# A change to a kernel

A Trainium2 kernel in Tile. Each change is traced through the code before it is run; then its result is given, and at the end why.

## The inputs

From the reference program:

~~~python
D_MODEL = 1024
BATCH = 1
SEQ = 1024
DEPTH = 1
MEM_LEN = 256
BRANCH_WIDTH = 512
N_BRANCHES = 5
GDN_HEADS = 4
GDN_HEAD_DIM = 128
GDN_CONV = 4
GDN_CHUNK = 64
CONF_WIDTH = 31
SWA_Q_HEADS = 8
SWA_KV_HEADS = 2
SWA_HEAD_DIM = 64
WINDOW = 128
REL_BUCKETS = 32
REL_MAX_DIST = 128
LRU_BLOCKS = 8
LRU_BLOCK_W = BRANCH_WIDTH // LRU_BLOCKS
LRU_CONV = 4
LRU_C = 8.0
XATTN_HEADS = 4
XATTN_HEAD_DIM = BRANCH_WIDTH // XATTN_HEADS
NORM_EPS = 1e-6
SPLIT_SIZES = (3 * BRANCH_WIDTH, BRANCH_WIDTH, GDN_HEADS, GDN_HEADS,
               2 * BRANCH_WIDTH, BRANCH_WIDTH,
               SWA_Q_HEADS * SWA_HEAD_DIM, 2 * SWA_KV_HEADS * SWA_HEAD_DIM, BRANCH_WIDTH,
               BRANCH_WIDTH, BRANCH_WIDTH,
               XATTN_HEADS * XATTN_HEAD_DIM, BRANCH_WIDTH,
               N_BRANCHES * D_MODEL)
IN_COLS = sum(SPLIT_SIZES)
_first_inputs = first_inputs
DEPTH_2 = 2
HEAD_DIM = 128
EPS = 1e-6
ROPE_THETA = 500000.0
ROT_DIM = HEAD_DIM // 4
N_MEM = 256
def setup_inputs(seed=0):
    out = dict(first_inputs(seed))
    for name, value in second_inputs(seed + 1).items():
        if name != "x":
            out[name + "_2"] = value
    return out
def setup_inputs(seed=0):
    import zlib
    import numpy as np
    out = dict(_drawn_inputs(seed))
    spreads = {}
    factors = {}
    for name, (base, spread) in spreads.items():
        noise = np.random.default_rng([zlib.crc32(name.encode()), seed]).standard_normal(out[name].shape)
        drawn = base * np.exp(spread * noise) if base else spread * noise
        out[name] = __import__('jax').numpy.asarray(drawn.astype(out[name].dtype))
    for name, factor in factors.items():
        out[name] = (out[name] * factor).astype(out[name].dtype)
    return out
~~~

## The kernel

This version passes the check below. Parts that the changes do not touch are left out, as marked.

~~~python
import math
from contextlib import ExitStack, contextmanager
from itertools import islice
import numpy as np
import concourse.bass as bass
import concourse.tile as tile
from concourse import mybir
from concourse._compat import with_exitstack
F32 = mybir.dt.float32
R32 = mybir.dt.float32r
I32 = mybir.dt.int32
AF = mybir.ActivationFunctionType
OP = mybir.AluOpType
# ... lines 14 to 23 left out
def _cols_block1():
# ... lines 25 to 44 left out
    put("gates", range(6920, 12040))
    return np.array(seq), o
_COLS, CH = _cols_block1()
# ... lines 48 to 102 left out
    same = (i[:, None] // 64) == (i[None, :] // 64)
# ... lines 104 to 132 left out
def layout(i):
    i = {k: np.asarray(v) for k, v in i.items()}
    w_in = i["w_in"][0]
    br = i["w_br"][0].copy()
    br[2] = br[2][_PAIR]
    a = {
        "x": i["x"][0], "mem": i["mem"][0], "mem2": i["mem_2"][0],
        "w_in": _chunks(w_in[:, _COLS]),
        "w_ab": np.ascontiguousarray(w_in[:, 2048:2056].reshape(8, 128, 8).transpose(1, 0, 2)),
# ... lines 142 to 149 left out
        "odd_w_in": _chunks(np.delete(i["odd_w_in_2"][0], np.s_[1024:2048], 1)),
        "odd_w_v": _row_parts(i["odd_w_in_2"][0][:, 1024:2048]),
        "odd_w_out": i["odd_w_out_2"][0],
        "w_pool": np.ascontiguousarray(i["even_w_pool_2"][0].transpose(1, 0, 2)),
        "ws": np.ascontiguousarray(i["odd_w_s_2"][0].transpose(2, 0, 1)),
# ... lines 155 to 161 left out
def weave(*gens, rates=()):
    live = [[0.0, i, g, rates[i] if i < len(rates) else 1.0] for i, g in enumerate(gens)]
    while live:
        e = min(live)
        try:
            c = next(e[2])
        except StopIteration:
            live.remove(e)
            continue
        e[0] += c / e[3]
        yield c / len(live)
def chain(*gens):
    for g in gens:
        yield from g
def run(gen):
    for _ in gen:
        pass
NRES = CO["onehot"][0]
class Kernel:
    def __init__(self, ctx, tc, I, O):
        self.ctx, self.tc, self.nc, self.I, self.O = ctx, tc, tc.nc, I, O
# ... lines 183 to 185 left out
        self.wp = pool("wp", 2)
        self.up = pool("up", 40)
        self.sp = pool("sp", 2)
        self.pj = pool("pj", 3, space=PSUM)
        self.ps = pool("ps", 5, space=PSUM)
        self.dp = pool("dp", 1, space=DRAM)
        self.ux = None
# ... lines 193 to 202 left out
        nc, I = self.nc, self.I
# ... lines 204 to 211 left out
    def B(self, ch):
        return self.prm[:, ch:ch + 1]
    def HB(self, ch):
        return self.hprm[:, ch:ch + 1]
    def u(self, name="u", dt=F32):
        return self.up.tile([128, 512], dt, name=name, tag="u")
    def x(self, name="x", dt=F32):
        return self.ux.tile([128, 512], dt, name=name, tag="x") if self.ux else self.u(name, dt)
    @contextmanager
    def phase(self, wide=1056, **pools):
        with ExitStack() as ctx:
            self.ux = None
            for n, b in pools.items():
                p = ctx.enter_context(self.tc.tile_pool(name=n, bufs=1 if n == "y" else b, reuse_waits="tile"))
                if n == "y":
                    self.y = p.tile([128, b, 1024], F32, name="ybig")
                else:
                    setattr(self, n, p)
            self.wide = wide
            yield
    def big(self, name="w4", n=1024, dt=F32):
        t = self.w4.tile([128, self.wide], dt, name=name, tag="w4")
        return t[:, :n]
    def pjt(self):
        return self.pj.tile([128, 512], F32, name="pj", tag="pj")
    def pst(self):
        return self.ps.tile([128, 512], F32, name="ps", tag="ps")
    def dram(self, name, shape):
        return self.dp.tile(list(shape), F32, name=name, tag=name)
    def small(self, name, n, bufs=2):
        return self.sp.tile([128, n], F32, name=name, tag=name, bufs=bufs)
    def rsqrt(self, out, v, n):
        V = self.nc.vector
# ... lines 245 to 247 left out
        V.tensor_scalar(y.bitcast(I32), v.bitcast(I32), 1, None, op0=OP.arith_shift_right)
# ... lines 249 to 254 left out
        V = self.nc.vector
# ... lines 256 to 262 left out
        V.tensor_scalar(yi, a.bitcast(I32), 1, None, op0=OP.arith_shift_right)
# ... lines 264 to 267 left out
    def split(self, hi, lo, src, scale=1.0, eng=None):
# ... lines 269 to 277 left out
        raw = self.wp.tile([128, 1024], F32, name="raw", tag="raw")[:, :n]
# ... lines 279 to 282 left out
            hi = self.wp.tile([128, 1024], R32, name="whi", tag="whi")[:, :n]
            lo = self.wp.tile([128, 1024], R32, name="wlo", tag="wlo")[:, :n]
        self.split(hi, lo, raw, eng=nc.gpsimd)
        return hi, lo
    def mm3(self, o, w, xs, h, kc):
# ... lines 288 to 290 left out
        for k in range(kc):
            xh, xl = xs[k][0][h], xs[k][1][h]
            sl = slice(k * 128, (k + 1) * 128)
            for p, (a, b) in enumerate(((hi, xh), (hi, xl), (lo, xh))):
# ... lines 295 to 301 left out
    def proj(self, ap, xs, use, kc=8):
        yield from self.turn()
        w = self.first.pop(ap.offset, None) if ap.tensor.name == self.I["w_in"].tensor.name else None
        w = w or self.load_w(ap, kc * 128)
        for h in range(2):
            p = self.pjt()
            yield from self.mm3(p, w, xs, h, kc)
            use(h, p)
        self.busy = False
    def proj_rows(self, w, xs, rows):
        nc = self.nc
        for c in range(w.shape[0]):
            yield from self.turn()
            ws = [self.load_w(w[c, kk], big=c % 2 == 1) for kk in range(2)]
            for t2 in range(4):
                p = self.pjt()
                for j in range(2):
                    o = p[:, j * 256:(j + 1) * 256]
                    h, sl = t2 // 2, slice((t2 % 2 * 2 + j) * 128, (t2 % 2 * 2 + j + 1) * 128)
                    for k in range(8):
                        wh, wl = (x[:, k % 4 * 256:(k % 4 + 1) * 256] for x in ws[k // 4])
                        xh, xl = xs[k][0][h][:, sl], xs[k][1][h][:, sl]
                        for n, (a, b) in enumerate(((xh, wh), (xl, wh), (xh, wl))):
                            nc.tensor.matmul(o, a, b, start=k == 0 and n == 0, stop=k == 7 and n == 2)
                        if k % 4 == 3:
                            yield 1.3
                r = self.x("v_row")
                nc.scalar.activation(r, p, AF.Copy)
                nc.sync.dma_start(rows[2 * t2:2 * t2 + 2, :, c * 256:(c + 1) * 256].rearrange("t p d -> p t d"),
                                  r.rearrange("p (t d) -> p t d", t=2))
            self.busy = False
    def row_ss(self, ss, src, scale=1.0):
        junk = self.sp.tile([128, 1024], mybir.dt.bfloat16, name="junk", tag="junk", bufs=1)
        self.nc.scalar.activation(junk[:, :src.shape[-1]], src, AF.Square, scale=scale, accum_out=ss)
    def rstd(self, out, ss, n, dim, scale=1.0):
        v = self.small("rstd_v", 64)[:, :n]
        self.nc.vector.tensor_scalar(v, ss, scale / dim, EPS, op0=OP.mult, op1=OP.add)
        self.rsqrt(out, v, n)
    def rows_to_h(self, rows, g, xs, half):
        nc = self.nc
        for k in range(8):
            p = self.pst()
            for t in range(4):
                nc.tensor.transpose(p[:, t * 128:(t + 1) * 128], rows[t][:, k * 128:(k + 1) * 128], self.ident)
# ... lines 346 to 349 left out
    def norm_x(self, src, g, first):
        nc = self.nc
        xs = [([], []) for _ in range(8)]
        rows = [self.big("xrow") for _ in range(8)]
        ss8, r8 = self.small("ss8", 8, bufs=1), self.small("r8", 8, bufs=1)
        def fetch(*ts):
            for t in ts:
                nc.sync.dma_start(rows[t], src[t * 128:(t + 1) * 128, :])
# ... lines 358 to 365 left out
        for half in range(2):
            if half == 0:
                ps = [self.pst() for _ in range(5)] + [self.pjt() for _ in range(3)]
            for t in range(4):
                x = rows[half * 4 + t]
# ... lines 371 to 377 left out
            if half:
                self.rows_to_h(rows[4:], g, xs, half)
# ... lines 380 to 386 left out
    def mem_norm(self, src, g, xs, tile, part):
        nc = self.nc
        rows = []
        ss, pr, r = self.small("ssm", 2), self.small("ssp", 4), self.small("rm", 2)
        for t in range(2):
            row = [tile() for _ in range(2)]
# ... lines 393 to 396 left out
            rows.append(row)
        self.rstd(r, ss, 2, 1024)
        for t in range(2):
            for h in range(2):
                nc.vector.tensor_scalar(rows[t][h], rows[t][h], r[:, t:t + 1], None, op0=OP.mult)
        yield 1.0
        for k in range(0, 8, 2):
            p = self.pst()
            hi, lo = part(), part()
            for j in range(2):
                for t in range(2):
                    nc.tensor.transpose(p[:, j * 256 + t * 128:j * 256 + (t + 1) * 128],
                                        rows[t][k // 4][:, (k % 4 + j) * 128:(k % 4 + j + 1) * 128], self.ident)
                sl = slice(j * 256, (j + 1) * 256)
# ... lines 411 to 413 left out
    def mem_kv(self, xs, ws):
        nc = self.nc
        for name, w in ws.items():
            out = self.dram(name, (4, 128, 512))
            self.kv[name] = out
# ... lines 419 to 441 left out
    def mem_attn_head(self, q, kv, h, out):
        nc = self.nc
        V, A, T = nc.vector, nc.scalar, nc.tensor
        t = self.x("ma_kv")
        nc.sync.dma_start(t, kv[h])
# ... lines 447 to 453 left out
        for g in range(4):
            den, mx, rd = (self.small(f"ma_{n}", 2, bufs=3) for n in ("den", "mx", "rd"))
            p = self.pst()
            for j in range(2):
                sl = slice((g % 2 * 2 + j) * 128, (g % 2 * 2 + j + 1) * 128)
                for n, (o, a, b) in enumerate(mm(p[:, j * 256:(j + 1) * 256], [x[:, sl] for x in q[g // 2]],
# ... lines 460 to 464 left out
            for j in range(2):
                A.activation(e[:, j * 256:(j + 1) * 256], p[:, j * 256:(j + 1) * 256], AF.Exp, scale=sc,
                             bias=mx[:, j:j + 1], accum_out=den[:, j:j + 1])
# ... lines 468 to 481 left out
            for m in range(2):
                sv, sp = slice(256 + m * 128, 256 + (m + 1) * 128), slice(m * 256, (m + 1) * 256)
                for n, (o, a, b) in enumerate(mm(po[:, (g % 2) * 256:(g % 2 + 1) * 256], (kvh[:, sv], kvl[:, sv]),
                                                 [x[:, sp] for x in pT])):
                    T.matmul(o, a, b, start=m == 0 and n == 0, stop=m == 1 and n == 2)
            if g % 2:
                sl = slice((g // 2) * 512, (g // 2 + 1) * 512)
                V.tensor_tensor(out[:, sl], out[:, sl], po, op=OP.mult)
            yield 1.5
    def gate_z(self, zap, xs, o, y, bias=None):
        nc = self.nc
        def use(h, z):
            sl = slice(h * 512, (h + 1) * 512)
            t, w = self.x("zt"), self.x("zw")
            if bias is None:
                nc.scalar.activation(t, z, AF.Tanh, scale=0.5)
                nc.vector.tensor_tensor(w, z, o[:, sl], op=OP.mult)
            else:
                nc.scalar.activation(t, z, AF.Tanh, scale=0.5, bias=self.HB(bias))
                nc.vector.scalar_tensor_tensor(w, z, self.B(bias), o[:, sl], op0=OP.add, op1=OP.mult)
            nc.vector.scalar_tensor_tensor(y[:, sl], t, 1.0, w, op0=OP.add, op1=OP.mult)
        yield from self.proj(zap, xs, use)
    def silu2(self, zap, xs, out, bias=None):
        nc = self.nc
        def use(h, z):
            sl = slice(h * 512, (h + 1) * 512)
            t = self.x("zt")
            if bias is None:
                nc.scalar.activation(t, z, AF.Tanh, scale=0.5)
            else:
                nc.scalar.activation(t, z, AF.Tanh, scale=0.5, bias=self.HB(bias))
                nc.scalar.activation(out[:, sl], z, AF.Identity, bias=self.B(bias))
            nc.vector.scalar_tensor_tensor(out[:, sl], t, 1.0, z if bias is None else out[:, sl], op0=OP.add,
                                           op1=OP.mult)
        yield from self.proj(zap, xs, use)
    def evac(self, dst, ch=None, scale=1.0):
        def use(h, p):
            d = dst[:, h * 512:(h + 1) * 512]
            if ch is None:
                self.nc.scalar.activation(d, p, AF.Copy, scale=scale)
            elif scale == 1.0:
                self.nc.scalar.activation(d, p, AF.Identity, bias=self.B(ch))
            else:
                assert scale == 0.5
                self.nc.scalar.activation(d, p, AF.Identity, scale=scale, bias=self.HB(ch))
        return use
    def evac_split(self, ch=None):
        nc = self.nc
        q = [(t[:, :512], t[:, 512:]) for t in (self.big("q_hl", dt=R32) for _ in range(2))]
        def use(h, p):
            hi, lo = q[h]
            if ch is None:
                self.split(hi, lo, p)
                return
            nc.scalar.activation(hi, p, AF.Identity, bias=self.B(ch))
            nc.vector.scalar_tensor_tensor(lo, p, self.B(ch), hi.bitcast(F32), op0=OP.add, op1=OP.subtract)
        return q, use
    def branch_e(self, xs, name, ys):
        nc = self.nc
        mkv = self.kv[name]
        W_ = self.I["w_in"]
        prev = None
        for h in range(5):
            gens = []
            if h < 4:
                o = self.big("eo")
                cq, cz = CH["e_q"] + h, CH["e_z"] + h
                q, use = self.evac_split(cq)
                gens.append(chain(self.proj(W_[cq], xs, use), self.silu2(W_[cz], xs, o, cz)))
            if prev is not None:
                gens.append(self.mem_attn_head(prev[0], mkv, h - 1, prev[1]))
            yield from weave(*gens, rates=(1.0, 0.501))
# ... lines 554 to 557 left out
        V, nc = self.nc.vector, self.nc
# ... lines 559 to 561 left out
        V.tensor_tensor(a, a, x, op=OP.min)
        nc.scalar.activation(e, a, AF.Exp)
        V.tensor_scalar(z, e, 2.0, None, op0=OP.add)
        V.reciprocal(z, z)
        V.tensor_tensor(z, z, e, op=OP.mult)
        V.tensor_tensor(q, z, z, op=OP.mult)
# ... lines 568 to 570 left out
        V.scalar_tensor_tensor(a, a, 2.0, z, op0=OP.add, op1=OP.mult)
        V.scalar_tensor_tensor(out, x, 0.0, a, op0=OP.max, op1=OP.add)
    def conv(self, out, src, taps, w, bias=None):
        V = self.nc.vector
        if bias is None:
            V.tensor_scalar(out, src[:, :1024], w[:, 0:1], None, op0=OP.mult)
        else:
            V.tensor_scalar(out, src[:, :1024], w[:, 0:1], bias, op0=OP.mult, op1=OP.add)
# ... lines 579 to 581 left out
    def branch_d(self, xs, ys):
        nc = self.nc
        V, A = nc.vector, nc.scalar
        W_ = self.I["w_in"]
# ... lines 586 to 594 left out
        def rec(c, cb, y):
            w = self.x("d_w")
            nc.gpsimd.memset(w[:, :256], 0.0)
            for n, name in enumerate(("d_w_a", "d_w_x")):
# ... lines 599 to 604 left out
            for h in range(2):
                sl = slice(h * 512, (h + 1) * 512)
# ... lines 607 to 610 left out
                A.activation(t, pr, AF.Tanh, scale=0.5, bias=hb[:, c:c + 1])
                A.activation(b, pi, AF.Tanh, scale=0.5, bias=hb[:, 4 + c:5 + c])
                A.activation(a, t, AF.Exp, scale=hc[:, c:c + 1], bias=hc[:, c:c + 1])
                A.activation(th, t, AF.Tanh, scale=hc[:, 4 + c:5 + c], bias=hc[:, 4 + c:5 + c])
# ... lines 615 to 638 left out
    def branch_b_conv(self, xs, rows):
        nc = self.nc
        A, T = nc.scalar, nc.tensor
        V = nc.vector
        W_ = self.I["w_in"]
# ... lines 644 to 657 left out
        for c in range(5):
            gens = []
            if c < 4:
# ... lines 661 to 663 left out
                def use(h, p, buf=buf, cb_=cb_):
                    t = self.x("b_t")
                    A.activation(t, p, AF.Tanh, scale=0.5, bias=self.HB(cb_))
                    sl = slice(30 + h * 512, 30 + (h + 1) * 512)
                    V.scalar_tensor_tensor(buf[:, sl], t, 1.0, buf[:, sl], op0=OP.add, op1=OP.mult)
# ... lines 669 to 674 left out
    def branch_b(self, xs):
        nc = self.nc
        V, A = nc.vector, nc.scalar
# ... lines 678 to 686 left out
        for half in range(2):
            rows = []
            for j in range(4):
                t = half * 4 + j
                if j % 2 == 0:
                    pair = self.big("b_row")
# ... lines 693 to 723 left out
    def branch_c(self, xs, ys):
        nc = self.nc
        V, A, T = nc.vector, nc.scalar, nc.tensor
        W_ = self.I["w_in"]
# ... lines 728 to 758 left out
        def attn(j, q, o):
# ... lines 760 to 762 left out
            for bp in range(4):
# ... lines 764 to 784 left out
                for hh in range(2):
                    hd = j + 4 * hh
                    A.activation(es[:, 2 * hh:2 * hh + 2], nm[:, 2 * hh:2 * hh + 2], AF.Exp,
                                 bias=self.P("c_sinks", hd))
# ... lines 789 to 838 left out
    def gsm(self, name, n, bufs=2):
        return self.gp.tile([128, n], F32, name=name, tag=name, bufs=bufs)
    def a_gates(self, xs):
        nc = self.nc
        V, A, T = nc.vector, nc.scalar, nc.tensor
        raw = self.big("a_wab")
# ... lines 845 to 849 left out
        for h in range(2):
            p = self.pjt()
            yield from self.mm3(p, (hi, lo), xs, h, 8)
            A.activation(ab[:8, h * 512:(h + 1) * 512], p[:8], AF.Identity, bias=self.P("b_ab")[:8])
# ... lines 854 to 861 left out
        A.activation(bv, ba[:, 0:4], AF.Tanh, scale=0.5)
        V.tensor_scalar(beta, beta, 0.5, 0.5, op0=OP.mult, op1=OP.add)
# ... lines 864 to 877 left out
        for n, c in enumerate(("ubd", "blk", "e0", "e1")):
# ... lines 879 to 890 left out
        dbt = self.dram("a_bt", (32, 128))
# ... lines 892 to 896 left out
    def a_qkv(self, xs):
        nc = self.nc
        V, A, T = nc.vector, nc.scalar, nc.tensor
        self.a_fm = self.dram("a_fm", (4, 2, 128, 1024))
        self.a_rows = self.dram("a_rows", (4, 128, 2, 1024))
        ss = self.gsm("a_ss", 64, bufs=1)
        def post(h, w, cb):
# ... lines 904 to 906 left out
            for hf in range(2):
                sl = slice(hf * 512, (hf + 1) * 512)
                t = self.u("a_t")
                A.activation(t, y[:, sl], AF.Tanh, scale=0.5)
# ... lines 911 to 928 left out
        for n in range(13):
# ... lines 930 to 932 left out
            if n < 12:
                h, w = divmod(n, 3)
                ch = CH["a_qkv"] + w * 4 + h
                cb = self.big("a_cb", 1027)
                nc.gpsimd.memset(cb[:, :3], 0.0)
                gens.append(self.proj(self.I["w_in"][ch], xs, self.evac(cb[:, 3:], ch)))
            if prev is not None:
                gens.append(post(*prev))
            yield from weave(*gens, rates=(1.0, 1.201))
            prev = (h, w, cb)
        r = self.gsm("a_rq", 64, bufs=1)
        V.tensor_scalar(ss, ss, EPS, None, op0=OP.add)
# ... lines 945 to 956 left out
        self.a_sc = self.dram("a_sc", (4, 4, 1024))
# ... lines 958 to 967 left out
    def a_stage1(self):
        nc = self.nc
        V, A, T, P = nc.vector, nc.scalar, nc.tensor, nc.gpsimd
        G = self.ag["G"]
        self.a_ll = self.dram("a_ll", (4, 128, 1024))
        self.a_rec = self.dram("a_rec", (4, 128, 2, 1024))
        self.a_sys = self.dram("a_sys", (32, 4, 32, 32))
        for h in range(4):
            ll = self.big("a_ll")
            for hf in range(2):
                sl = slice(hf * 512, (hf + 1) * 512)
# ... lines 979 to 981 left out
                for n, t in enumerate((sk, sq, qd, dt)):
# ... lines 983 to 987 left out
                for j in range(4):
                    ts = slice(j * 128, (j + 1) * 128)
# ... lines 990 to 995 left out
                for x, p in ((k, pk), (q, pq)):
                    for j in range(4):
                        ts = slice(j * 128, (j + 1) * 128)
# ... lines 999 to 1005 left out
            for b in range(4):
                r = slice(b * 32, (b + 1) * 32)
# ... lines 1008 to 1010 left out
    def a_solve(self):
        nc = self.nc
        V = nc.vector
        L = self.big("a_L")
        nc.sync.dma_start(L, self.a_sys.rearrange("u b j i -> (u b) (j i)"))
        nb = self.ag["nb"]
        Lv = L.rearrange("p (j i) -> p j i", j=32)
# ... lines 1018 to 1031 left out
        self.a_T = self.dram("a_T", (2, 32, 4, 32, 32))
        for n, x in enumerate((X, XT)):
            nc.sync.dma_start(self.a_T[n].rearrange("u b i c -> (u b) (i c)"), x)
        yield 2.0
    def a_head(self, h, y):
        nc = self.nc
        V, A, T, P = nc.vector, nc.scalar, nc.tensor, nc.gpsimd
# ... lines 1039 to 1048 left out
        for t in range(8):
            c = h * 8 + t
            col = slice(c, c + 1)
            ts = slice(t * 128, (t + 1) * 128)
            kv = self.g128("a_in", 2)
            nc.sync.dma_start(kv.rearrange("p (w d) -> p w d", w=2), self.a_rows[h, :, :, ts])
# ... lines 1055 to 1068 left out
            P.tensor_scalar(kb, kv[:, :128], s["kb"][:, col], None, op0=OP.mult)
            P.tensor_scalar(kd, kv[:, :128], s["kd"][:, col], None, op0=OP.mult)
            P.tensor_scalar(vb, kv[:, 128:], s["vb"][:, col], None, op0=OP.mult)
# ... lines 1072 to 1085 left out
            for x in range(2):
                r, q = slice(x * 64, (x + 1) * 64), slice((1 - x) * 64, (2 - x) * 64)
                cs = slice(x * 128, (x + 1) * 128)
# ... lines 1089 to 1106 left out
        for hf in range(2):
# ... lines 1108 to 1111 left out
            sl = slice(hf * 512, (hf + 1) * 512)
            V.scalar_tensor_tensor(y[:, sl], p, self.P("a_norm_g"), y[:, sl], op0=OP.mult, op1=OP.mult)
        yield 1.0
    def branch_a(self, xs, ys):
# ... lines 1116 to 1118 left out
        for h in range(5):
            gens = []
            if h < 4:
                y = self.big("a_oo")
                gens.append(self.silu2(self.I["w_in"][CH["a_z"] + h], xs, y, CH["a_z"] + h))
            gens.append(self.a_head(h - 1, prev) if prev is not None else self.a_solve())
            yield from weave(*gens, rates=(1.0, 0.933))
# ... lines 1126 to 1128 left out
    def gate_plain(self, xs, ch, gt):
        def use(h, p):
            t = self.u("g_t")
            self.nc.scalar.activation(t, p, AF.Tanh, scale=0.5, bias=self.HB(CH["gates"] + ch))
            self.nc.sync.dma_start(gt[ch][:, h * 512:(h + 1) * 512], t)
        yield from self.proj(self.I["w_in"][CH["gates"] + ch], xs, use)
    def combine(self, xs, T):
        nc = self.nc
        V, A = nc.vector, nc.scalar
        for k in range(4):
            m = [self.big("t_f") for _ in range(2)]
            t = [m[0][:, :512], m[1][:, :512], m[0][:, 512:], m[1][:, 512:]]
            f11, f21 = self.pst(), self.pst()
            for f, i, j in ((f11, 0, 0), (t[2], 0, 1), (t[1], 1, 1), (f21, 1, 0)):
                hi, lo = (xs[4 * i + k][n][j].bitcast(F32) for n in range(2))
                V.tensor_tensor(f, hi, lo, op=OP.add)
            V.tensor_tensor(t[0], t[2], f11, op=OP.subtract)
            V.tensor_tensor(t[2], t[1], t[2], op=OP.subtract)
            V.tensor_tensor(t[1], t[1], t[0], op=OP.subtract)
            V.tensor_tensor(t[3], f21, t[1], op=OP.subtract)
            for n in (0, 2, 1, 3):
                hi, lo = self.x("t_hi", R32), self.x("t_lo", R32)
# ... lines 1151 to 1163 stand in the diff
        l0 = self.wp.tile([128, 1024], R32, name="wlo", tag="wlo")
# ... lines 1165 to 1172 stand in the diff
                                      (s4, raw[0][:, R], s2, OP.subtract, hb, lb, R)):
            V.tensor_tensor(o, x, y, op=op)
            self.split(h[:, sl], l[:, sl], o, eng=G)
# ... lines 1176 to 1182 stand in the diff
        def mm(o, a, b):
            hi, lo = a
            for k in range(4):
                sl = slice(k * 128, (k + 1) * 128)
# ... lines 1187 to 1202 stand in the diff
        p = mm(self.pjt(), w["3"], T[2])
# ... lines 1204 to 1226 stand in the diff
        todo = [(n, d) for n in (4, 3, 2, 1, 0) for d in range(8)]
        ts = {}
        def fetch():
            if todo:
                n, d = todo.pop(0)
                for h in range(2):
                    ts[n, d, h] = self.u("g_t")
                    nc.sync.dma_start(ts[n, d, h], gt[n * 8 + d][:, h * 512:(h + 1) * 512])
# ... lines 1235 to 1245 left out
        def branch(i, n, d, yx):
            def use(h, p):
                t = ts.pop((n, d, h))
                dst = self.y[:, d, h * 512:(h + 1) * 512]
                o = dst if i == 0 else t
                V.scalar_tensor_tensor(o, t, 1.0, p, op0=OP.add, op1=OP.mult)
                if i:
                    nc.gpsimd.tensor_tensor(dst, dst, o, op=OP.add)
            fetch()
            yield from self.proj(self.I["w_br"][n, d], yx, use, kc=4)
        order = (4, 3, 2, 1, 0)
        yx = [([], []) for _ in range(4)]
        run(results(0, order[0], yx))
        for _ in range(6):
            fetch()
        for i, n in enumerate(order):
            nxt = [([], []) for _ in range(4)]
            also = results(i + 1, order[i + 1], nxt) if i < 4 else tail
            yield from weave(chain(*(branch(i, n, d, yx) for d in range(8))), also)
            yx = nxt
    def w_rows(self, w, kc, c, ws, tile, raw):
        nc = self.nc
        for k in range(kc):
            t = raw("w_raw")
            nc.sync.dma_start(t, w[k * 128:(k + 1) * 128, c * 512:(c + 1) * 512])
            src = t
            t = tile(k)
            hi, lo = (self.u("ohi", R32), self.u("olo", R32)) if t is None else (t[:, :512], t[:, 512:])
            self.split(hi, lo, src, eng=nc.gpsimd if k % 2 else nc.vector)
            ws.append((hi, lo))
            yield 1.0
    def out_rows(self, w, kc, ws, use):
        nc = self.nc
        half = kc // 2
        nxt = []
        load = self.w_rows(w, kc, 1, nxt, lambda k: None, self.x)
        for c in range(2):
            for t in range(8):
                p = self.pjt()
                for kk in range(2):
# ... lines 1286 to 1294 left out
                    for j in range(half):
                        k = kk * half + j
                        sl = slice(j * 128, (j + 1) * 128)
                        wh, wl = ws[k]
                        for n, (x, y) in enumerate(((hi, wh), (hi, wl), (lo, wh))):
                            nc.tensor.matmul(p, x[:, sl], y, start=k == 0 and n == 0, stop=k == kc - 1 and n == 2)
                    yield 0.65 * half
                use(t, c, p)
                for _ in range(kc // 6):
                    next(load, None)
            ws = nxt
    def x1_rows(self, w, ws, gpost, src, dst, g, xs):
        nc = self.nc
        V = nc.vector
        gp = self.big("gpost")
        nc.sync.dma_start(gp, bass.AP(tensor=gpost.tensor, offset=gpost.offset, ap=[[0, 128], [1, 1024]]))
        st, late, scr = [], [], self.dram("y_c0", (8, 128, 512))
        sa = self.small("ssa", 16, bufs=1)
        def use(t, c, p):
            self.row_ss(sa[:, c * 8 + t:c * 8 + t + 1], p)
            if c == 0:
                V.tensor_scalar(sa[:, t:t + 1], sa[:, t:t + 1], 1024 * EPS, None, op0=OP.add)
                y = self.x("y_c0")
                V.tensor_copy(y, p)
                nc.sync.dma_start(scr[t], y)
                return
            x, y = self.big("x1"), self.big("y1")
            nc.sync.dma_start(x, src[t * 128:(t + 1) * 128, :])
            nc.sync.dma_start(y[:, :512], scr[t])
            nc.scalar.activation(y[:, 512:], p, AF.Copy)
            late.append((t, x, y))
            if t > 0:
                finish(*late[t - 1])
            if t == 7:
                finish(*late[7])
# ... lines 1330 to 1336 left out
        yield from self.out_rows(w, 8, ws, use)
# ... lines 1338 to 1345 left out
    def res_rows(self, w, ws, src, dst, last, half=None):
        nc = self.nc
        def use(t, c, p):
            ts = slice(t * 128, (t + 1) * 128)
            if c == 0:
                x = self.x("x2a")
                nc.sync.dma_start(x, src[ts, :512])
                nc.vector.tensor_tensor(x, x, p, op=OP.add)
                nc.sync.dma_start(dst[ts, :512], x)
                return
            x = self.big("x2")
            nc.sync.dma_start(x[:, :512], dst[ts, :512])
            nc.sync.dma_start(x[:, 512:], src[ts, 512:])
            if half:
                half(t, x)
            nc.vector.tensor_tensor(x[:, 512:], x[:, 512:], p, op=OP.add)
            last(t, x)
        yield from self.out_rows(w, 12, ws, use)
    def res_norm(self, w, ws, src, dst, g, xs):
# ... lines 1365 to 1368 left out
        yield from self.res_rows(w, ws, src, dst, last)
    def res_final(self, w, ws, src, dst, gain, out):
# ... lines 1371 to 1387 left out
        yield from self.res_rows(w, ws, src, dst, last, half)
    def rope(self):
        nc = self.nc
        V, A = nc.vector, nc.scalar
        inv = self.C("inv")[:32]
        pos = self.big("r_pos", dt=I32)[:32]
        src = self.I["pos"]
# ... lines 1395 to 1397 left out
        V.tensor_scalar(ang, kf, inv, None, op0=OP.mult)
# ... lines 1399 to 1409 left out
        A.activation(cos, ang, AF.Sin, scale=0.5)
        V.tensor_tensor(cos, cos, cos, op=OP.mult)
# ... lines 1412 to 1414 left out
    def qk_rope(self, ap, xs, dil, q):
        nc = self.nc
        V = nc.vector
        n = 512 // dil
        swap = [(a + 16) % 32 for a in range(32)]
        def use(h, p):
            sl = slice(h * 512, (h + 1) * 512)
            qv = q.rearrange("p (r n) -> p r n", r=dil)[:, :, h * n:(h + 1) * n]
            nc.scalar.activation(qv, p.rearrange("p (n r) -> p r n", r=dil), AF.Copy)
            m = self.x("r_m")
            V.tensor_tensor(m[:32], p[:32], self.cos[:, sl], op=OP.mult)
            V.stream_shuffle(m[32:64], p[:32], swap)
            s = self.x("r_s")[:32]
            nc.gpsimd.tensor_tensor(s, m[32:64], self.sin[:, sl], op=OP.mult)
            nc.gpsimd.tensor_tensor(qv[:32], m[:32].rearrange("p (n r) -> p r n", r=dil),
                                    s.rearrange("p (n r) -> p r n", r=dil), op=OP.add)
        yield from self.proj(ap, xs, use)
    def dil_unit(self, g, h, q, k, vr, st):
        nc = self.nc
        V, A, T = nc.vector, nc.scalar, nc.tensor
        sc = 128.0 ** -0.5
        dil = (1, 4, 16)[g]
        for half in range(2):
            po = self.pst()
            for pr in range(2):
                us = [half * 4 + pr * 2 + s for s in range(2)]
# ... lines 1441 to 1444 left out
                for s, j in enumerate(us):
# ... lines 1446 to 1450 left out
                for s, j in enumerate(us):
                    x0 = wid[s]
                    sl = slice(s * 256 + x0, (s + 1) * 256)
# ... lines 1454 to 1456 left out
                V.tensor_scalar(nm, st[:, us[0]:us[1] + 1, h, 0], -sc, None, op0=OP.mult)
                yield 1.0
                pt = self.pst()
                for s, j in enumerate(us):
                    x0 = wid[s]
                    sl = slice(s * 256 + x0, (s + 1) * 256)
                    A.activation(e[:, sl], e[:, sl], AF.Exp, scale=sc, bias=nm[:, s:s + 1],
# ... lines 1464 to 1470 left out
                else:
                    for s in range(2):
                        sl = slice(s * 256 + wid[s], (s + 1) * 256)
                        V.tensor_copy(pT[:, sl], pt[:, sl])
                for s, j in enumerate(us):
# ... lines 1476 to 1488 left out
    def dilated(self, xs, rows, st):
        nc = self.nc
        V, A, T = nc.vector, nc.scalar, nc.tensor
        W_ = self.I["even_w_in"]
        def produce(h, g, q, k, vr):
            dil = (1, 4, 16)[g]
            v = vr.rearrange("p (a b d) -> p a b d", b=2, d=128)
            for b in range(1 if g == 0 else 2):
# ... lines 1497 to 1503 left out
                nc.sync.dma_start(dst, bass.AP(tensor=rows.tensor, offset=rows.offset + off * 512 + h * 128,
                                               ap=ap + [[1, 128]]))
            yield from self.qk_rope(W_[g * 8 + h], xs, dil, q)
            yield from self.qk_rope(W_[g * 8 + 4 + h], xs, dil, k)
        prev = None
        for n in range(13):
# ... lines 1510 to 1516 left out
            yield from weave(*gens, rates=(1.0, 0.402))
            prev = (g, h, q, k, vr, st[g])
    def dil_merge(self, st):
        nc = self.nc
        V, A, T = nc.vector, nc.scalar, nc.tensor
        sc = 128.0 ** -0.5
        nat = [st[0]]
        for g in (1, 2):
            scr = self.dram(f"d_scr{g}", (128, 64))
# ... lines 1526 to 1558 left out
        scr = self.dram("d_cg", (3, 4, 8, 128))
# ... lines 1560 to 1562 left out
        for h in range(4):
            for hf in range(2):
                sl = slice(hf * 512, (hf + 1) * 512)
# ... lines 1566 to 1577 left out
    def pools(self, xs):
        nc = self.nc
        V, A, T = nc.vector, nc.scalar, nc.tensor
        wpl = self.rp.tile([128, 512], F32, name="p_w")
        nc.sync.dma_start(wpl.rearrange("p (g d) -> p g d", g=4), self.I["w_pool"])
        for g in range(4):
# ... lines 1584 to 1586 left out
            yield from self.proj(self.I["even_w_in"][24 + g], xs, self.evac(x[:, 32:]))
# ... lines 1588 to 1606 left out
    def mem_attn(self, w, wz, xs, kv, c0):
        prev = None
        for h in range(5):
            gens = []
            if h < 4:
                q, use = self.evac_split()
                gens.append(chain(self.proj(w[h], xs, use), self.merges(h + 1),
                                  self.silu2(wz[h], xs, self.y[:, c0 + h])))
            if prev is not None:
                gens.append(self.mem_attn_head(prev, kv, h - 1, self.y[:, c0 + h - 1]))
            yield from weave(*gens, rates=(1.0, 0.503))
            prev = q
    def zs(self, wz, xs, c0, c1):
        for c in range(c0, c1):
            yield from self.gate_z(wz[c], xs, self.y[:, c], self.y[:, c])
    def even(self, xs, kv, tail):
        W_ = self.I["even_w_in"]
        rows = self.dram("ev_v", (8, 128, 512))
        self.merged = 0
        for i, _ in enumerate(self.proj_rows(self.I["even_w_v"], xs, rows)):
            if i == 4:
                self.rope()
            yield _
        st = [self.rp.tile([128, 8, 4, 2], F32, name=f"d_st{g}") for g in range(3)]
        yield from self.dilated(xs, rows, st)
        yield from weave(self.dil_merge(st), self.pools(xs), self.mem_attn(W_[28:32], W_[40:44], xs, kv, 8),
# ... lines 1633 to 1639 stand in the diff
        ws = self.big("o_ws")
        nc.sync.dma_start(ws.rearrange("p (g t) -> p g t", g=8), self.I["ws"])
        wv = ws.rearrange("p (g t) -> p g t", g=8)
        V.tensor_tensor(wv, wv, self.C("upper")[:, None, :].to_broadcast([128, 8, 128]), op=OP.mult)
        bias = self.big("o_b")
        src = self.I["bs"]
        nc.sync.dma_start(bias, bass.AP(tensor=src.tensor, offset=src.offset, ap=[[0, 128], [1, 1024]]))
        ones = self.x("o_ones")[:, :128]
        V.memset(ones, 1.0)
        for h in range(2):
            p = self.pst()
            T.matmul(p, ones, ws[:, h * 512:(h + 1) * 512], start=True, stop=True)
            for g in range(4):
# ... lines 1653 to 1660 stand in the diff
                row = self.big("o_row")
                nc.sync.dma_start(row, rows[t])
                st = self.small("o_st", 12)
                mv, rs = self.small("o_mv", 2), self.small("o_rs", 1)
                for h in range(2):
                    V.bn_stats(st[:, h * 6:(h + 1) * 6], row[:, h * 512:(h + 1) * 512])
                V.bn_aggr(mv, st)
                self.rsqrt1(rs, mv[:, 1:2], 1.0)
                V.tensor_scalar(row, row, mv[:, 0:1], rs, op0=OP.subtract, op1=OP.mult)
                yield 4.0
                for h in range(2):
                    p = self.pst()
                    for g in range(4):
                        gg = h * 4 + g
                        T.matmul(p[:, g * 128:(g + 1) * 128], row[:, gg * 128:(gg + 1) * 128],
                                 ws[:, gg * 128:(gg + 1) * 128], start=True, stop=True)
                    for g in range(4):
                        gg = h * 4 + g
# ... lines 1679 to 1692 stand in the diff
        x1, x2, x3 = (self.dram(f"x{n}", (1024, 1024)) for n in (1, 2, 3))
        ys = [self.dram(f"ys{n}", (4, 128, 1024)) for n in range(5)]
        self.kv = {}
        new = lambda: [([], []) for _ in range(8)]
        with self.phase(w4=13, gp=2, ux=8):
            xs = self.norm_x(I["x"], "g_pre", [I["w_in"][CH["a_qkv"]], I["w_in"][CH["a_qkv"] + 4]])
            mem, half = [], []
            def part():
# ... lines 1701 to 1704 left out
            kv = chain(self.mem_norm(I["mem"], "g_mem", mem, lambda: self.x("mrow"), part),
# ... lines 1706 to 1708 left out
            others = chain(weave(kv, c, rates=(0.63, 1)), e, weave(d, g, rates=(1.0, 0.394)))
            run(weave(self.branch_a(xs, ys[0]), self.branch_b(xs), others, rates=(1.0, 0.797, 1.0)))
        gt = self.dram("gt", (40, 128, 1024))
        self.order = [n * 8 + d for n in (4, 3, 2, 1, 0) for d in range(8)]
        with self.phase(w4=6, ux=32, wide=1024):
            run(self.gates(xs, gt))
        with self.phase(y=8):
            ws, mem = [], []
            with self.phase(w4=6, ux=16, wide=1024):
                run(self.merge(gt, ys, weave(
                    self.w_rows(I["w_out"], 8, 0, ws, lambda k: None, self.u),
                    self.mem_norm(I["mem2"], "g_mem_2", mem, lambda: self.u("mrow"), lambda: self.u("mpart", R32)),
                    rates=(1.0, 0.897))))
            xs = new()
            with self.phase(w4=9, ux=10, wide=1024):
                run(weave(self.x1_rows(I["w_out"], ws, I["g_post"], I["x"], x1, "even_norm_g_2", xs),
                          self.mem_kv(mem, {"kv2": I["w_kv2"], "kv3": I["w_kv3"]}),
                          rates=(1.907, 1.0)))
        with self.phase(w4=8, y=12, rp=1):
            ws = []
            run(self.even(xs, self.kv["kv2"], self.w_rows(I["even_w_out"], 12, 0, ws,
                                                          lambda k: self.big("w_o", dt=R32) if k < 8 else None,
# ... lines 1731 to 1739 stand in the diff
@with_exitstack
def tile_hybrid_then_even_odd(ctx, tc, I, O):
    Kernel(ctx, tc, I, O).whole()
def kernel(**inputs):
    import concourse.bacc as bacc
    from concourse.bass_utils import run_bass_kernel_spmd
    arrays = layout(inputs)
    nc = bacc.Bacc("TRN2", target_bir_lowering=False, num_devices=1)
    I = {n: nc.dram_tensor(f"in_{n}_dram", a.shape, mybir.dt.from_np(a.dtype), kind="ExternalInput").ap()
# ... lines 1749 to 1754 left out
~~~

## The check

Each version is built for the chip and then run in the instruction-level simulator with its race detector on. The run must end, and the outputs must be finite and agree with the reference within bounds. A version can fail by a data race, a semaphore race, a deadlock, NaN or inf, wrong values, a read of memory that it has not written, or a refusal by the build. The simulator fills memory that was never written with NaN and refuses most reads of bytes that still belong to an earlier tile. Tile gives a tile its slot at its first write; tiles of one tag take their slots in the order in which the code first writes them, while other ready work may be reordered; a deadlock over slots is found when the kernel is built.

## Change 1, to the kernel above

~~~diff
--- before.py
+++ after.py
@@ -1151,13 +1151,13 @@
                 self.split(hi, lo, t[n], eng=nc.gpsimd if n in (0, 2) else V)
                 T[n].append((hi, lo))
             yield 9.0
-    def gate_weights(self, ch):
+    def pair_weights(self, aps, tight=False):
         nc = self.nc
         V, A, G = nc.vector, nc.scalar, nc.gpsimd
         raw = []
-        for j in range(2):
+        for ap in aps:
             t = self.wp.tile([128, 1024], F32, name="raw", tag="raw")
-            nc.sync.dma_start(t, self.I["w_in"][CH["gates"] + ch + j])
+            nc.sync.dma_start(t, ap)
             raw.append(t)
         L, R = slice(0, 512), slice(512, 1024)
         h0 = self.wp.tile([128, 1024], R32, name="whi", tag="whi")
@@ -1165,8 +1165,12 @@
         self.split(h0, l0, raw[0], eng=G)
         h22, l22 = self.u("whi", R32), self.u("wlo", R32)
         self.split(h22, l22, raw[1][:, R], eng=G)
+        if tight:
+            m = [self.big("s_f") for _ in range(2)]
+            s1, s2, s3, s4 = m[0][:, L], m[0][:, R], m[1][:, L], m[1][:, R]
+        else:
+            s1, s2, s3, s4 = (self.u("s_f") for _ in range(4))
         ha, la, hb, lb = (self.big("s_w", dt=R32) for _ in range(4))
-        s1, s2, s3, s4 = (self.u("s_f") for _ in range(4))
         for o, x, y, op, h, l, sl in ((s1, raw[1][:, L], raw[1][:, R], OP.add, ha, la, L),
                                       (s2, s1, raw[0][:, L], OP.subtract, ha, la, R),
                                       (s3, raw[0][:, L], raw[1][:, L], OP.subtract, hb, lb, L),
@@ -1176,7 +1180,7 @@
         return {"11": (h0[:, L], l0[:, L]), "12": (h0[:, R], l0[:, R]), "22": (h22, l22),
                 "1": (ha[:, L], la[:, L]), "2": (ha[:, R], la[:, R]),
                 "3": (hb[:, L], lb[:, L]), "4": (hb[:, R], lb[:, R])}
-    def gate_pair(self, xs, T, w, ch, gt):
+    def pair(self, xs, T, w, use):
         nc = self.nc
         V, A = nc.vector, nc.scalar
         B = lambda i, j: [(xs[4 * i + k][0][j], xs[4 * i + k][1][j]) for k in range(4)]
@@ -1187,16 +1191,13 @@
                 for p, (x, y) in enumerate(((hi, b[k][0]), (hi, b[k][1]), (lo, b[k][0]))):
                     nc.tensor.matmul(o, x[:, sl], y, start=k == 0 and p == 0, stop=k == 3 and p == 2)
             return o
-        def out(i, j, t, src):
-            A.activation(t, src, AF.Tanh, scale=0.5, bias=self.HB(CH["gates"] + ch + i))
-            nc.sync.dma_start(gt[ch + i][:, j * 512:(j + 1) * 512], t)
-        u1, u2, u3, u5 = (self.u("g_t") for _ in range(4))
+        u1, u2, u3, u5 = (self.u("s_o") for _ in range(4))
         A.activation(u1, mm(self.pjt(), w["11"], B(0, 0)), AF.Copy)
         p = mm(self.pst(), w["2"], T[1])
         V.tensor_tensor(u2, u1, p, op=OP.add)
         p = mm(self.pst(), w["12"], B(1, 0))
         V.tensor_tensor(u1, u1, p, op=OP.add)
-        out(0, 0, u1, u1)
+        use(0, 0, u1)
         p = mm(self.pst(), w["1"], T[0])
         A.activation(u5, p, AF.Copy)
         yield 10.9
@@ -1204,23 +1205,33 @@
         V.tensor_tensor(u3, u2, p, op=OP.add)
         V.tensor_tensor(u2, u2, u5, op=OP.add)
         nc.gpsimd.tensor_tensor(u5, u5, u3, op=OP.add)
-        out(1, 1, u5, u5)
+        use(1, 1, u5)
         p = mm(self.pst(), w["22"], T[3])
         V.tensor_tensor(u3, u3, p, op=OP.add)
-        out(1, 0, u3, u3)
+        use(1, 0, u3)
         p = mm(self.pjt(), w["4"], B(1, 1))
         V.tensor_tensor(u2, u2, p, op=OP.add)
-        out(0, 1, u2, u2)
+        use(0, 1, u2)
         yield 8.2
+    def pairs(self, xs, T, aps, uses, tight=False):
+        w = self.pair_weights(aps[0], tight)
+        for n, use in enumerate(uses):
+            nxt = self.pair_weights(aps[n + 1], tight) if n + 1 < len(aps) else None
+            yield from self.pair(xs, T, w, use)
+            w = nxt
     def gates(self, xs, gt):
         T = [[], [], [], []]
         plain = 4
         yield from weave(chain(*(self.gate_plain(xs, self.order[d], gt) for d in range(plain))), self.combine(xs, T))
-        w = self.gate_weights(self.order[plain])
-        for d in range(plain, 40, 2):
-            nxt = self.gate_weights(self.order[d + 2]) if d < 38 else None
-            yield from self.gate_pair(xs, T, w, self.order[d], gt)
-            w = nxt
+        chunks = self.order[plain::2]
+        def user(ch):
+            def use(i, j, t):
+                self.nc.scalar.activation(t, t, AF.Tanh, scale=0.5, bias=self.HB(CH["gates"] + ch + i))
+                self.nc.sync.dma_start(gt[ch + i][:, j * 512:(j + 1) * 512], t)
+            return use
+        W_ = self.I["w_in"]
+        yield from self.pairs(xs, T, [(W_[CH["gates"] + ch], W_[CH["gates"] + ch + 1]) for ch in chunks],
+                              [user(ch) for ch in chunks])
     def merge(self, gt, ys, tail):
         nc = self.nc
         V, A = nc.vector, nc.scalar
@@ -1633,7 +1644,29 @@
                          rates=(1.459,))
         yield from weave(self.zs(W_[32:], xs, 0, 4), islice(tail, 8))
         yield from tail
-    def odd(self, xs, kv, tail):
+    def odd_uz(self, xs, rows, uz):
+        nc = self.nc
+        V, A = nc.vector, nc.scalar
+        W_ = self.I["odd_w_in"]
+        T = [[], [], [], []]
+        yield from weave(self.proj_rows(self.I["odd_w_v"], xs, rows), self.combine(xs, T))
+        def user(c):
+            us = {}
+            def use(i, j, t):
+                if i == 0:
+                    us[j] = t
+                else:
+                    e = self.u("s_e")
+                    A.activation(e, t, AF.Tanh, scale=0.5)
+                    V.scalar_tensor_tensor(t, e, 1.0, t, op0=OP.add, op1=OP.mult)
+                    us[j, 1] = t
+                if j in us and (j, 1) in us:
+                    u, z = us[j], us[j, 1]
+                    nc.gpsimd.tensor_tensor(u, u, z, op=OP.mult)
+                    nc.sync.dma_start(uz[c][:, j * 512:(j + 1) * 512], u)
+            return use
+        yield from self.pairs(xs, T, [(W_[c], W_[12 + c]) for c in range(8)], [user(c) for c in range(8)], tight=True)
+    def odd(self, xs, kv, rows, uz, tail):
         nc = self.nc
         V, A, T = nc.vector, nc.scalar, nc.tensor
         W_ = self.I["odd_w_in"]
@@ -1653,8 +1686,6 @@
                 sl = slice(h * 512 + g * 128, h * 512 + (g + 1) * 128)
                 V.scalar_tensor_tensor(bias[:, sl], p[:, g * 128:(g + 1) * 128], self.P("odd_ln_b_2", h * 4 + g),
                                        bias[:, sl], op0=OP.mult, op1=OP.add)
-        rows = self.dram("od_v", (8, 128, 1024))
-        yield from self.proj_rows(self.I["odd_w_v"], xs, rows)
         def mix():
             for t in range(8):
                 ts = slice(t * 128, (t + 1) * 128)
@@ -1679,14 +1710,15 @@
                         V.scalar_tensor_tensor(self.y[:, gg, ts], p[:, g * 128:(g + 1) * 128], self.P("odd_ln_g_2", gg),
                                                bias[:, gg * 128:(gg + 1) * 128], op0=OP.mult, op1=OP.add)
                     yield 1.5
-        yield from weave(self.mem_attn(W_[8:12], W_[20:24], xs, kv, 8), mix(), rates=(1.0, 1.77))
-        for c in range(8):
-            def use(h, p, c=c):
-                sl = slice(h * 512, (h + 1) * 512)
-                V.tensor_tensor(self.y[:, c, sl], self.y[:, c, sl], p, op=OP.mult)
-            yield from self.proj(W_[c], xs, use)
-        yield from self.zs(W_[12:], xs, 0, 4)
-        yield from weave(self.zs(W_[12:], xs, 4, 8), islice(tail, 9))
+                if t % 4 == 3:
+                    sl = slice((t // 4) * 512, (t // 4 + 1) * 512)
+                    for c in range(8):
+                        f = self.u("o_uz")
+                        nc.sync.dma_start(f, uz[c][:, sl])
+                        (V if c % 2 else nc.gpsimd).tensor_tensor(self.y[:, c, sl], self.y[:, c, sl], f, op=OP.mult)
+                        yield 0.8
+        yield from weave(self.mem_attn(W_[8:12], W_[20:24], xs, kv, 8), chain(mix(), islice(tail, 4)),
+                         rates=(1.0, 1.77))
         yield from tail
     def whole(self):
         I = self.I
@@ -1731,9 +1763,12 @@
                                                           self.u)))
             xs = new()
             run(self.res_norm(I["even_w_out"], ws, x1, x2, "odd_norm_g_2", xs))
+        rows, uz = self.dram("od_v", (8, 128, 1024)), self.dram("od_uz", (8, 128, 1024))
+        with self.phase(w4=6, ux=32, wide=1024):
+            run(self.odd_uz(xs, rows, uz))
         with self.phase(w4=10, y=12, wide=1024):
             ws = []
-            run(self.odd(xs, self.kv["kv3"], self.w_rows(I["odd_w_out"], 12, 0, ws,
+            run(self.odd(xs, self.kv["kv3"], rows, uz, self.w_rows(I["odd_w_out"], 12, 0, ws,
                                                          lambda k: self.big("w_o", dt=R32) if k < 9 else None,
                                                          self.u)))
             run(self.res_final(I["odd_w_out"], ws, x2, x3, I["final_g"], self.O["out"]))
~~~

### Trace

1. Hunks in order.
 - `gate_weights` becomes `pair_weights(aps, tight)`. It touches wp tags raw/whi/wlo, tag u and tag w4. With `tight`, s1..s4 move from u to two w4 tiles.
 - `gate_pair` becomes `pair`; the tanh and the store of `out` move to `use`. Touches u, pj and ps.
 - `pairs` and `gates` are rewritten around callbacks.
 - `odd_uz` is new: `proj_rows` woven with `combine`, then eight pairs. Touches ux tag x, w4, wp, u, pj, ps, DRAM `rows` and `uz`.
 - `odd` loses `proj_rows`, the u product and `zs`; `mix` now loads `uz`; the tail islice becomes 4.
 - `whole` gets DRAM `od_v` and `od_uz`, and a phase `w4=6, ux=32, wide=1024`.

2. `gates`. `chunks = self.order[plain::2]` is entries 4, 6, ..., 38, or 18 values. The order runs in groups of eight, so `ch` and `ch + 1` are neighbours, as before. `use(0,0,u1)`, `(1,1,u5)`, `(1,0,u3)` and `(0,1,u2)` carry the same (i, j) as the old `out` calls. The tanh in place on `t` matches the old call with `src = t`. In `pairs`, `nxt` is None for the last n. This path is unchanged.

3. `tight` and tag w4, six slots. First writes per pair come in the order m0 (s1), ha, la, m1 (s3), hb, lb. Pair 0 fills six slots. Pair 1: m0' takes m0's slot after its splits, ha1 takes m1's, and la1 has none left. Does pair 0 need anything behind la1? Its matmuls read h0, l0, h22, l22, ha0..lb0, T and `xs`, all written before. After `w["2"]` and `w["1"]`, ha0 and la0 are free, so la1 and m1' follow; after `w["3"]` and `w["4"]`, hb1 and lb1 follow. Pair 1's raw tiles wait only for pair 0's splits. This tag alone forms no cycle.

4. Tag u, 40 slots. `xs` is read in several phases and so likely does not live in a phase pool. If it holds 8 x 2 x 2 = 32 u tiles, 8 remain: h22/l22 of two pairs take 4, and u1, u2, u3, u5 take 4. Then `e = self.u("s_e")` for (1,1) has no slot. Is that a cycle? `mm(self.pst(), w["22"], T[3])` needs no u tile, and after it pair n's h22/l22 are free, so `s_e` can start. The lines allocating `xs` are left out, but this count would resolve either way.

5. `odd_uz`, tag x of ux, 32 slots. `def x` takes from `self.ux` when the phase has one, and this phase has `ux=32`. Two writers draw on the tag. In `combine`, `hi, lo = self.x("t_hi", R32), self.x("t_lo", R32)` runs for four n in each of four k: 4 x 4 x 2 = 32 tiles, all appended to `T`. In `proj_rows`, `r = self.x("v_row")` runs for each of 4 columns c (`rows` is 1024 wide, 256 per c) and 4 t2: 16 tiles. By contrast `gate_plain`, the earlier partner of `combine` under `ux=32`, uses `self.u("g_t")`. In the removed code `proj_rows` ran in a phase without ux, where `x` falls back to `u`.

6. Are all v_rows written before T fills the pool? `weave` advances the generator with the least cost. `combine` yields 9.0 per k: k=0 at 0, k=1 at 9, k=2 at 18, k=3 at 27. `proj_rows` yields 1.3 four times per t2, 5.2 per v_row and about 83 in all. At cost 27.3, 21 yields have gone by, which is five v_rows. Then k=3 writes the last eight T tiles. Any extra yields inside `turn`, left out, would only raise `proj_rows`'s cost and so put T earlier. The five early v_rows free their slots after their DMAs, so T takes all 32. About eleven v_rows remain in the code after that.

7. When does a T slot come free? `pair` reads `T[1]`, `T[0]`, `T[2]` and `T[3]` whole in every one of the eight pairs: `mm(self.pst(), w["2"], T[1])`, `mm(self.pst(), w["1"], T[0])`, `mm(self.pjt(), w["3"], T[2])` and `mm(self.pst(), w["22"], T[3])`. The last readers are in the eighth pair. So the sixth v_row, at c=1, t2=1, waits for matmuls of the last pair.

8. Could the pairs be reordered ahead of the stalled `proj_rows`? They need tag pj, `pool("pj", 3, space=PSUM)`. Each `p = self.pjt()` in `proj_rows` is released by `nc.scalar.activation(r, p, AF.Copy)`, which writes the v_row. With the sixth v_row stuck, p tiles 6, 7 and 8 fill the three slots. The ninth has none. The pair's first product, `mm(self.pjt(), w["11"], B(0, 0))`, is a later first write in the same tag, so it stands behind the ninth through sixteenth p. u1 is never written, nor u2 from it, so the pair cannot drain its ps tiles.

9. Cycle: v_row 6 waits for a T slot; T waits for the eighth pair; the pairs wait for a pj slot; pj waits for v_row 6. No link depends on timing: slot order within a tag follows code order, and T is live in full. Could another pool serve the v_row? No: `x` tests only `self.ux`, set by this phase for its whole length.

10. Remaining places. `uz` is written by `nc.sync.dma_start(uz[c][:, j * 512:(j + 1) * 512], u)` for both j and c 0..7 before `mix` reads it, and `rows` before `mix` too. `use` holds `us[j]` until the partner arrives; z gets `(tanh(z/2)+1)*z`, the same factor as `gate_z`. `nc.gpsimd.tensor_tensor(u, u, z, ...)` works on SBUF tiles, and GpSimd meets no PSUM operand, which the Trainium skill's PSUM page forbids. In `mix`, the multiply for t = 3 covers columns 0:512, already written by t = 0..3. The w4 sharing between `load_w(..., big=...)` and `combine` cannot be settled, since those lines are left out.

11. Weighing: numbers, operands and DRAM ordering hold in the printed lines. The ring in step 9 is certain and is met when slots are assigned during the build, before any value is computed. The forecast is a deadlock over slots in `odd_uz`, between tag x of ux and tag pj.

Verdict before the run: it deadlocks (chance of passing: 4 in 100).

### Result

The version deadlocked.

~~~text
DeadlockException: Deadlock detected!
Tile v_row_21993 (needed by I-21994, InstActivation from kernel.py::329) is waiting for a slot of tag 'x' of pool 'ux' (bufs=32); all of that tag's slots are held by t_hi_21585, t_hi_21589, t_hi_21593, t_hi_21597, t_hi_21689, t_hi_21693, t_hi_21697, t_hi_21701, t_hi_21809, t_hi_21813, t_hi_21817, t_hi_21821, t_hi_21941, t_hi_21945, t_hi_21949, t_hi_21953, t_lo_21586, t_lo_21590, t_lo_21594, t_lo_21598, t_lo_21690, t_lo_21694, t_lo_21698, t_lo_21702, t_lo_21810, t_lo_21814, t_lo_21818, t_lo_21822, t_lo_21942, t_lo_21946, t_lo_21950, t_lo_21954.
Tile whi_22544 (needed by I-22546, InstActivation from kernel.py::271) is waiting for a slot of tag 'whi' (without tag= or offset=, a tile's tag is its name) of pool 'wp' (bufs=2); all of that tag's slots are held by whi_22102, whi_22108.
Tile pj_22112 (needed by I-22113, InstMatmult from kernel.py::325) is waiting for a slot of tag 'pj' (without tag= or offset=, a tile's tag is its name) of pool 'pj' (bufs=3); all of that tag's slots are held by pj_21916, pj_21996, pj_22048.
Tile raw_22570 (needed by I-22571, InstDMACopy from kernel.py::1160) is waiting for a slot of tag 'raw' (without tag= or offset=, a tile's tag is its name) of pool 'wp' (bufs=2); all of that tag's slots are held by raw_22540, raw_22542.
Tile s_w_22555 (needed by I-22560, InstTensorTensor from kernel.py::272) is waiting for a slot of tag 'w4' of pool 'w4' (bufs=6); all of that tag's slots are held by s_f_22552, s_w_22554, whi_22322, whi_22328, wlo_22323, wlo_22329.
If the tiles on a line above must be live at the same time, raise bufs= for their tag or give some of them another tag.
  line 1786, in kernel: with tile.TileContext(nc) as tc:
~~~

## Trying a fix

Steps 5 to 9 found this ring: `v_row_21993` finds tag x's 32 slots held by 16 t_hi and 16 t_lo tiles, and `pj_22112` stands behind it. The v_row must leave ux; tag u served the same rows in `even`, and needs no larger phase.

~~~diff
--- before.py
+++ after.py
@@ -326,5 +326,5 @@
                         if k % 4 == 3:
                             yield 1.3
-                r = self.x("v_row")
+                r = self.u("v_row")
                 nc.scalar.activation(r, p, AF.Copy)
                 nc.sync.dma_start(rows[2 * t2:2 * t2 + 2, :, c * 256:(c + 1) * 256].rearrange("t p d -> p t d"),
~~~

In `even`, `x` already fell back to `u`, so only `odd_uz` changes. If `xs` holds 32 of the 40 u slots, eight remain; each v_row is released by its DMA, which waits for no T tile. The phase keeps its size. The pairs then run for the first time: `s_e` must wait for h22 or l22 after `w["22"]`, which needs no u tile. Unrun `odd_uz` and `mix` code, with its values and left-out lines, remains the risk; a pass is likely. Chance of passing: 84 in 100.

The patched version passed the check.

The run confirms that moving v_row to tag u ends the deadlock and that nothing behind it fails the check; the patched version was not run on a chip. It cures the fault and keeps the whole change, but v_rows now share u with `xs`. "The v_row must leave ux" is too strong: spare ux slots would also break the ring, if they fit. That `xs` holds 32 u slots remains a guess at left-out lines.

## Why change 1 failed

A tile keeps its slot until its last reader, and later tiles of its tag are first written in code order; a ring of such waits deadlocks. The order within a tag comes from the check's description of Tile, the ring from the code and the message.

In the kernel before the change, `proj_rows` ran in phases without ux, where `x` falls back to `u`, and `gate_plain`, woven with `combine`, used `self.u("g_t")`.

On a chip. The build stops while the instructions are being ordered, so no program exists and nothing reaches a chip.

The trace in hindsight. Steps 5 and 7 to 9 decided it, and they hold. The count in step 6 (21 yields, 27.3, five v_rows before k=3) rested on the left-out `turn`. The ids bear it out: the k=3 tiles, t_hi_21941 to t_lo_21954, fall between pj_21916 and v_row_21993, and whi_22102 and whi_22108 precede pj_22112, which fits c=2 and so makes the stalled row the sixth.

Step 10 left the w4 sharing open. The message shows two whi and two wlo tiles in that tag, beside one `s_f` and one `s_w`, with another `s_w` waiting. The patched version keeps w4=6, so that sharing alone does not deadlock. Step 4's count for tag u stayed conditional, and the pass with v_row added to u agrees with its conclusion. Step 3 says too little on one point: pair 1's raw tiles wait not only for pair 0's splits but also for the operations that write s1 to s4, which read pair 0's raw tiles. Those need nothing of pair 1, so no cycle follows.

To carry over. When a helper that allocates through a phase-dependent choice such as `x` is moved into another phase, count which long-lived tiles fill that tag there, and check whether their last readers wait, directly or through another tag, for the helper's own tiles.
